# Bidirectional chunked recurrence layer with convolution branch, then spectral convolution layer

A Trainium2 kernel in Tile, and a series of changes to it. Each change is traced through the code, then its result is given.

The kernel loads tokens and modulation weights, normalises and transposes the input, and forms projections by three-term hi/lo matmuls in `mm3`. A loop of 12 stages, with the first two states' `light` and `heavy` and the first state's `solve` and `merge` ahead of it, prepares each context or latent state with `light`, `heavy`, `solve` and `merge`, then advances it in 64-token chunks with `chain_ctx` or `chain_lat`, forward and backward together. TensorE writes eight PSUM banks under the tags `mm0`, `mm1`, `at` (two slots), `zo` (two slots), `uh0` and `uh1`, while ScalarE and VectorE read them out into SBUF tiles such as `UV`, `O` and `H`. Tile orders engines through data dependencies and slot releases, and `pinned` adds edges that keep the chain's matmuls in written order. `finish` normalises the chain output and stores it to `ysp`, from which `outproj` and a second, DFT-based layer continue.

## The inputs

The reference program's inputs, by name, type and shape:

~~~text
x: float32 [1, 512, 1024]
c: float32 [1, 1024]
ctx: float32 [1, 256, 1024]
c_ctx: float32 [1024]
mod_w: float32 [2, 1024, 3072]
mod_b: float32 [2, 3072]
g_pre: float32 [2, 1024]
g_post: float32 [2, 1024]
ev_w_in: float32 [1, 1024, 8192]
ev_w_out: float32 [1, 2048, 1024]
ev_mu_rkv: float32 [1, 3, 1024]
ev_mu_wa: float32 [1, 2, 1024]
ev_w0: float32 [1, 2, 1024]
ev_w1: float32 [1, 2, 1024, 64]
ev_w2: float32 [1, 2, 64, 1024]
ev_a0: float32 [1, 2, 1024]
ev_a1: float32 [1, 2, 1024, 64]
ev_a2: float32 [1, 2, 64, 1024]
ev_k_k: float32 [1, 1024]
ev_k_a: float32 [1, 1024]
ev_r_k: float32 [1, 2, 16, 64]
ev_lnx_w: float32 [1, 1024]
ev_lnx_b: float32 [1, 1024]
ev_sc_w: float32 [1, 3, 1024]
od_w_in: float32 [1, 1024, 6144]
od_dw_w: float32 [1, 31, 2048]
od_dw_b: float32 [1, 2048]
od_ln_w: float32 [1, 2048]
od_ln_b: float32 [1, 2048]
od_w_out: float32 [1, 2048, 1024]
~~~

## The kernel

This version passes the check below. Parts that the changes do not touch are left out, as marked.

~~~python
import math
from contextlib import ExitStack, nullcontext
import concourse.bass as bass
import concourse.tile as tile
from concourse import mybir
from concourse._compat import with_exitstack
F32 = mybir.dt.float32
F32R = mybir.dt.float32r
AF = mybir.ActivationFunctionType
ALU = mybir.AluOpType
PSUM = bass.MemoryType.PSUM
DRAM = bass.MemoryType.DRAM
P = 128
D = 1024
KT = 8
SEQ = 512
CTX = 256
TOK = CTX + SEQ
NPAIR = 8
CH = 64
NCTX = CTX // CH
NLAT = SEQ // CH
NCH = NCTX + NLAT
EC = 2048
NDFT = 79
NPROD = 119
LIGHT_AFTER = ((0, None, 0), (None, 1, 4))
HEAVY_AFTER = ((3, None, 3, 2), (5, None, None, None))
CONV_AFTER = (0, 2, 7, 6)
PA_ORDER = ((0, 1), (1, 0), (1, 1), (0, 0))
HEAVY = ("ANB", "ANBV")
STAGE = ("KLSMVHvF", "OPLSMHF", "OSPLMHFC")
FILL_R = (0, 0, 2, 3, 4, 4, 4, 4)
FILL_Z = (0, 1, 1, 1, 3, 3, 3, 3)
ZR = (slice(0, 64), slice(64, 128))
KAPPA = math.exp(-0.5)
RMS_EPS = 1e-6
LN_EPS = 1e-5
GN_EPS = 64e-5
COLS = ([("c", 8), ("c_ctx", 8)],
# ... lines 41 to 45 left out
def kernel_body(ctx: ExitStack, tc: tile.TileContext, I: dict, out: bass.AP):
    nc = tc.nc
    V, S, G, T = nc.vector, nc.scalar, nc.gpsimd, nc.tensor
    def mm(o, lhsT, rhs, start, stop):
        env["pe"] = T.matmul(o, lhsT, rhs, start=start, stop=stop)
        return env["pe"]
    def mm3(o, ah, al, bh, bl, start, stop, go=mm):
        go(o, ah, bh, start, False)
        go(o, ah, bl, False, False)
        go(o, al, bh, False, stop)
    cp = ctx.enter_context(tc.tile_pool(name="cp", bufs=1))
    dp = ctx.enter_context(tc.tile_pool(name="dp", bufs=1, space=DRAM))
    def const(name, shape, dt=F32):
        return cp.tile(shape, dt, tag=name, name=name)
    ident = const("ident", [P, P])
    epsr = const("epsr", [P, 4])
    G.memset(epsr[:, 0:1], RMS_EPS)
# ... lines 63 to 65 left out
    G.memset(ones, 1.0)
    nc.sync.dma_start(ident, I["ident"])
    colsrc = {
        "g_pre0": I["g_pre"][0], "mod_b0": I["mod_b"][0], "c": I["c"][0], "c_ctx": I["c_ctx"],
# ... lines 70 to 83 left out
    def col(nm, j, n=1):
        gi, off, _ = colpos[nm]
        return colt[gi][:, off + j : off + j + n]
# ... lines 87 to 93 left out
    ysp = dp.tile([16, P, SEQ], F32, tag="ysp", name="ysp")
    psp = dp.tile([NPAIR, 4, P, SEQ], F32, tag="psp", name="psp")
    x1d = dp.tile([4, P, D], F32, tag="x1d", name="x1d")
    h0d = dp.tile([NPAIR, P, P], F32, tag="h0d", name="h0d")
    dwd = dp.tile([NPROD, EC], F32, tag="dwd", name="dwd")
    gvd = dp.tile([2, D], F32, tag="gvd", name="gvd")
    ps = ctx.enter_context(tc.tile_pool(name="ps", bufs=1, space=PSUM))
    w_in = I["ev_w_in"][0]
    wo = I["ev_w_out"][0]
    ORDER = list(range(8, 16)) + list(range(8))
    env = {"lo": V, "first": False}
    def bank(name, tag):
        return ps.tile([P, 512], F32, tag=tag, name=name, bufs=2 if tag in ("at", "zo") else 1)
    def hilo(src, raw, hi, lo, eng=nc.sync):
        if eng:
            eng.dma_start(raw if len(src.shape) == 2 else raw.rearrange("p (k c) -> p k c", c=src.shape[2]), src)
        else:
            raw = src
        S.copy(hi, raw)
        env["lo"].tensor_tensor(out=lo, in0=raw, in1=hi, op=ALU.subtract)
        return hi, lo
    def outproj(m0, tags, ks, held, early=lambda k: (None, None, None), between={}):
        acc = [[bank(f"o{m0 + m}{n}", tags[2 * m + n]) for n in range(2)] for m in range(2)]
        for k in ks:
            y, yr, ws = early(k)
            if y is None:
                y = op.tile([P, 512], F32R, tag="y", name=f"y{m0}_{k}", bufs=4)
# ... lines 121 to 123 left out
            else:
                if yr is None:
                    yr = op.tile([P, 256], F32, tag="yr", name=f"yr{m0}_{k}", bufs=4)
                hilo(ysp[k, :, m0 * P : m0 * P + 2 * P], yr, yh, yl)
            if k not in held:
                if ws is None:
                    ws = [op.tile([P, D], F32, tag="wr", name=f"wr{m0}_{k}", bufs=3)] + [
                        op.tile([P, D], F32R, tag="w", name=f"w{x}{m0}_{k}", bufs=6) for x in "hl"]
                held[k] = hilo(wo[k * P : (k + 1) * P, :], *ws)
            wh, wl = held[k]
            for m in range(2):
                ms = slice(m * P, (m + 1) * P)
                for n in range(2):
                    ns = slice(n * 512, n * 512 + 512)
                    mm3(acc[m][n], yh[:, ms], yl[:, ms], wh[:, ns], wl[:, ns], k == ks[0], k == ks[-1])
            if k in between:
                between[k]()
        return acc
    l0, rs = ExitStack(), ExitStack()
    flip = {"mm": 0, "at": 0}
    I32 = mybir.dt.int32
    RMAGIC = float(0x5F3759DF - (1 << 22) - (1 << 31))
    def ps_mm(name):
        flip["mm"] ^= 1
        return ps.tile([P, 512], F32, tag=f"mm{flip['mm']}", name=name)
    def ps_at(name):
        return ps.tile([P, 512], F32, tag="at", name=name, bufs=2)
    cvp = l0.enter_context(tc.tile_pool(name="cvp", bufs=1, reuse_waits="tile"))
    hlp = rs.enter_context(tc.tile_pool(name="hlp", bufs=1, reuse_waits="tile", side="right"))
    wp = rs.enter_context(tc.tile_pool(name="wp", bufs=2, reuse_waits="tile", side="right"))
    wk = l0.enter_context(tc.tile_pool(name="wk", bufs=1, reuse_waits="tile"))
    NBUF = {"tmp": 3, "bon": 3, "AR": 6, "BK": 2, "BKt": 4, "UV": 2, "E": 2, "PC0": 4, "PC1": 4, "rnq": 2,
            "H": 2}
    SIZE = {"AR": D, "BK": 1536, "BKt": D, "UV": 2 * D, "O": 768, "X": D, "E": 4 * D, "P": 528, "H": 256, "HP": 256,
            "h0": 256, "PC0": 8, "PC1": 8, "rnq": 48, "xtmp": 144}
    def w(tag, name, dt=F32):
        return wk.tile([P, SIZE.get(tag, 512)], dt, tag=tag, name=name, bufs=NBUF.get(tag, 1))
    def ch3(t, x=CH):
        return t.rearrange("p (c x) -> p c x", x=x)
    def small(name, shape):
        return cvp.tile(shape, F32, tag=name, name=name)
# ... lines 165 to 168 left out
    maskE = small("maskE", [P, 3, P])
    scm = small("scm", [P, NLAT * 66])
    sg = small("sg", [P, NLAT, 66])
    cx = small("cx", [P, NLAT, 66])
    Nt = small("Nt", [P, 16, 32])
    ss6 = small("ss6", [P, 16])
    mwB = [cvp.tile([P, SEQ], F32, tag=f"{t}{z}", name=f"mwb{t}{z}") for t in ("tanhl", "xal") for z in range(2)]
    lorl = []
    class Rows:
        def __init__(self, tiles):
            self.tiles = tiles
        def __getitem__(self, key):
            p, kt, c = key
            return self.tiles[kt // 4][p, kt % 4, c]
    hlat = tuple(Rows([hlp.tile([P, 4, SEQ], F32R, tag=t + "0", name=t + "0")]) for t in ("hlh", "hll"))
    mwH = [hlp.tile([P, 4, SEQ], F32, tag=t + "1", name="mw" + t) for t in ("hlh", "hll")]
    hlp.tile([P, 8], F32, tag="pad", name="padh")
# ... lines 186 to 189 left out
    uhs = [ps.tile([P, 512], F32, tag=f"uh{i}", name=f"uh{i}") for i in range(2)]
    half = {}
    def hc(nmh, j):
        return hcol[:, half[nmh] + j : half[nmh] + j + 1]
    def start():
        def rows(gi, eng):
            rw = w(("P", "k_", "v_", "r_")[gi], f"rows{gi}")
            n_all = 0
            for nm, n in COLS[gi]:
                src = colsrc[nm]
                while len(src.shape) > 1:
                    src = src.rearrange("a b -> (a b)" if len(src.shape) == 2 else "a b c -> (a b c)")
                eng.dma_start(rw[n_all : n_all + n, 0:P], src.rearrange("(a b) -> a b", b=P))
                n_all += n
            return rw, n_all
        def turn(gi, rw, n_all):
            pt = ps_at(f"rowsT{gi}")
            T.transpose(pt[:, :n_all], rw[:n_all, 0:P], ident[:n_all, :n_all])
            V.tensor_copy(colt[gi], pt[:, :n_all])
        turn(0, *rows(0, nc.scalar))
        S.activation(s2[:, :, 0], col("c", 0, 8), AF.Silu)
        S.activation(s2[:, :, 1], col("c_ctx", 0, 8), AF.Silu)
        dft = w("xtmp", "dft")[:31, :NPROD]
        tokt = [w("AR", f"tok{j}") for j in range(6)]
        for j in range(6):
            nc.sync.dma_start(tokt[j], I["ctx"][0, j * P : (j + 1) * P, :] if j < 2 else
                              I["x"][0, (j - 2) * P : (j - 1) * P, :])
        uvt = [w("UV", f"uvt{k}") for k in range(2)]
        mws = [E1[:, D * q : D * q + D] for q in range(4)] + [w("X", "mw4"), uvt[1][:, D : 2 * D], uvt[0][:, D : 2 * D]]
        mws = [t.rearrange("p (s c) -> p s c", s=2) for t in mws]
# ... lines 220 to 227 left out
        nc.gpsimd.dma_start(dft, I["dft"])
        whs = []
        for n in range(4):
            ns = slice(n * 512, n * 512 + 512)
            dww = w("lwh", "dww3") if n == 3 else cvp.tile([P, SEQ], F32, tag=("cg", "yb", "gz")[n], name=f"dww{n}")
            nc.gpsimd.dma_start(dww[:31], I["od_dw_w"][0, :, ns])
            pw = ps_mm(f"pwh{n}") if n % 2 else uhs[n // 2]
            mm(pw[:NPROD], dft, dww[:31], True, True)
            wh = w(("kk", "kd", "a", "lwl")[n], f"wh{n}")
            with tc.issue_after(sq_.ins):
                S.copy(wh[:NPROD], pw[:NPROD])
            whs.append((ns, wh))
        rws = [rows(gi, nc.gpsimd) for gi in (1, 2, 3)]
        mods = I["mod_w"][0, :, 0 : 2 * D].rearrange("p (s a c) -> p s a c", s=2, a=2)
        def mod_half(a, homes):
            mp = ps.tile([P, 512], F32, tag="zo", name=f"mp{a}", bufs=2)
            V.memset(mp, 0.0)
            mps = []
            for i in range(4):
                for kt in (2 * i, 2 * i + 1):
                    env["last"] = nc.sync.dma_start(mws[homes[kt]], mods[kt * P : (kt + 1) * P, :, a])
                go = pinned()
                for q in (2, 3, 0, 1):
                    kt = 2 * i + q // 2
                    with tc.high_priority() if q != 2 else nullcontext():
                        mp_ = go(mp[32 * q : 32 * q + 2, :], s2[:, kt, :], mws[homes[kt]][:, q % 2], i == 0, i == 3)
                mps.append(mp_.ins)
            return mp, mps
        def mod_cols(a, mp):
# ... lines 257 to 259 left out
            mt = ps.tile([P, 512], F32, tag="zo", name=f"mt{a}", bufs=2)
            for j in range(4):
                T.transpose(mt[:, j * P : (j + 1) * P], mrow[:, j * P : (j + 1) * P], ident)
            sl = slice(4 * a, 4 * a + 4)
            mc = modc0.rearrange("p (s k) b -> p s k b", s=2)[:, :, sl]
# ... lines 265 to 272 left out
        def turned(a, mps):
            for kt in range(4 * a, 4 * a + 4):
                for i, (j0, nj, o0) in enumerate(((0, 2, 1), (2, 4, 259))):
                    pt = ps_mm(f"xt{kt}{i}") if kt % 2 else uhs[i]
                    with tc.issue_after(mps[kt // 2]):
                        for j in range(nj):
                            T.transpose(pt[:, j * P : (j + 1) * P], tokt[j0 + j][:, kt * P : (kt + 1) * P], ident)
                    (V.tensor_copy if i else S.copy)(hp[kt][:, o0 : o0 + nj * P], pt[:, : nj * P])
        def made(a):
            for kt in range(4 * a, 4 * a + 4):
                for (z, n, d0) in ((1, CTX, 1), (0, SEQ, 259)):
                    hv = hp[kt][:, d0 : d0 + n]
                    dh_, dl_ = (hch, hcl) if z else hlat
                    S.activation(dh_[:, kt, :], hv, AF.Identity, scale=gsc0[:, kt, z : z + 1], bias=modc0[:, kt, z : z + 1])
                    if z == 0 and kt % 2:
                        S.activation(hv, hv, AF.Identity, scale=gsc0[:, kt, z : z + 1], bias=modc0[:, kt, z : z + 1])
                    else:
# ... lines 290 to 308 left out
        for h, t in zip(hlat, ("hlh", "hll")):
            h.tiles.append(hlp.tile([P, 4, SEQ], F32R, tag=t + "1", name=t + "1"))
# ... lines 311 to 324 left out
    def start_w1():
        w1 = []
        for x, tags in (("w", ("tmp", "tmp")), ("a", ("tmp", "r_"))):
            w1.append([w(t, f"{x}1{b}").rearrange("p (k z r) -> p k z r", k=4, z=2) for b, t in enumerate(tags)])
            for b in range(2):
# ... lines 330 to 337 left out
    def lora(hp, w1, between):
        pwl, pal = (ps.tile([P, 512], F32, tag="zo", name=n, bufs=2) for n in ("pwl", "pal"))
        pwc = ps_at("pwc")
        for kt in range(KT):
            h1 = hp[kt][:, 1:771]
            dh = w("AR", f"dh{kt}")[:, 0:770]
            V.tensor_tensor(out=dh, in0=hp[kt][:, 0:770], in1=hp[kt][:, 2:772], op=ALU.add)
            for (zi, pl) in ((0, pwl), (1, pal)):
# ... lines 346 to 354 left out
        lorl.extend([cvp.tile([P, SEQ], F32R, tag=f"{t}{z}", name=f"{t}{z}") for z in range(2)] for t in ("tanhl", "xal"))
# ... lines 356 to 365 left out
    def lo_for(nm):
        env["lo"] = V
    def w_half(src, name):
        raw = wp.tile([P, 512], F32, tag="wr", name="wr" + name, bufs=2)
        hi, lo = (wp.tile([P, 512], F32R, tag="w" + x, name=f"w{x}{name}", bufs=3) for x in "hl")
        with tc.high_priority() if env["first"] else nullcontext():
            return hilo(src, raw, hi, lo)
    def early_w(cb, raw):
        res = []
        for b in range(2):
            t = w("AR", f"wk1{b}", F32R)
            src = w_in[512 * b : 512 * b + 512, cb * P : (cb + 1) * P].rearrange("(k p) c -> p k c", p=P)
            res.append(hilo(src, raw[:, 512 * b : 512 * b + 512], t[:, 0:512], t[:, 512:1024]))
        return res
    def load_w(cb, name):
        lo_for(name)
        src = w_in[:, cb * P : (cb + 1) * P].rearrange("(k p) c -> p k c", p=P)
        return [w_half(src[:, 4 * b : 4 * b + 4, :], f"{name}{b}") for b in range(2)]
    def proj(wt, o, h):
        for kt in range(KT):
            ks = slice(kt % 4 * P, kt % 4 * P + P)
            wh, wl = wt[kt // 4]
            mm3(o, wh[:, ks], wl[:, ks], h[0][:, kt, :], h[1][:, kt, :], kt == 0, kt == KT - 1)
    def shifted(pl, res, p, which):
        j, n = which * 8 + p, pl.shape[1]
        S.activation(res, pl, AF.Copy, scale=omu[:, j : j + 1])
        V.scalar_tensor_tensor(out=res[:, 1:n], in0=pl[:, 0 : n - 1], scalar=hmu[:, j : j + 1],
                               in1=res[:, 1:n], op0=ALU.mult, op1=ALU.add)
        V.scalar_tensor_tensor(out=res[:, 0 : n - 1], in0=pl[:, 1:n], scalar=hmu[:, j : j + 1],
                               in1=res[:, 0 : n - 1], op0=ALU.mult, op1=ALU.add)
    def project(p, which, rc=None, between=None):
# ... lines 397 to 408 left out
        rl = cvp.tile([P, SEQ], F32, tag=tag, name="l" + nm)
        shifted(pl, rl, p, which)
        nc.gpsimd.dma_start(psp[p, which], rl)
    def state(lat, x):
        ps_ = [x] if lat else [2 * x, 2 * x + 1]
        m = SEQ // len(ps_)
        return {"lat": lat, "nm": ("l" if lat else "c") + str(x), "p": x,
                "parts": [(p, slice(j * m, (j + 1) * m)) for j, p in enumerate(ps_)]}
# ... lines 417 to 427 left out
    def prep_lat(p):
        st = state(True, p)
        st["H"] = w("h0", f"h0_{p}")[:, 0:P].rearrange("p (z x) -> p z x", z=2)
        for which in (1, 2, 0):
            t = w("rkv"[which] + "_", "rkv"[which] + st["nm"])
            nc.gpsimd.dma_start(t, psp[p, which])
            st["rkv"[which]] = t
        nc.gpsimd.dma_start(st["H"], h0d[p].rearrange("p (z x) -> p z x", z=2))
        return st
    def anchored(st, i):
        es = ExitStack()
        if st is not None and i is not None:
            for x in st["anc"][min(i, len(st["anc"]) - 1)]:
                es.enter_context(tc.issue_after(x))
        return es
    def rsqrt(y, hx, u):
        V.tensor_scalar(out=y.bitcast(I32), in0=hx.bitcast(I32), scalar1=-0.5, scalar2=RMAGIC, op0=ALU.mult, op1=ALU.add)
        for _ in range(3):
            V.tensor_tensor(out=u, in0=y, in1=y, op=ALU.mult)
            V.tensor_tensor(out=u, in0=u, in1=hx, op=ALU.mult)
            V.scalar_tensor_tensor(out=y, in0=u, scalar=1.5, in1=y, op0=ALU.subtract, op1=ALU.mult)
    def light(st, an=None, mid=None):
        la = LIGHT_AFTER[an is not None and an["lat"]]
        with anchored(an, la[0]):
            light0(st)
        for z in range(2):
            with anchored(an, la[z + 1]):
                lightz(st, z)
            if z == 0 and mid:
                mid()
# ... lines 458 to 477 left out
        def low_(i, z, name):
            pl = ps_at(name)
            if lat:
                mm(pl, lwh[:, i, z, :], lorl[i][z], True, False)
                mm(pl, lwl[:, i, z, :], lorl[i][z], False, True)
            else:
                rows = slice(64 * z, 64 * z + 64)
                for lw, (_, cs) in zip(lws, parts):
                    mm(pl[:, cs], lw[rows, i, :], lorc[i][rows, :], True, True)
            return pl
# ... lines 488 to 510 left out
    def buf(tag, st, z=0):
        key = (tag, st["lat"], st["p"] % 2, z)
        if key not in bufs:
            if tag == "E" and not st["lat"]:
                t = E1[:, st["p"] % 2 * 2 * D : st["p"] % 2 * 2 * D + 2 * D]
            else:
                t = w(tag, "%s%d%d%d" % key)
            bufs[key] = t.rearrange("p (h q x) -> p h q x", h=2, q=16) if tag == "E" else ch3(t, P)
        return bufs[key]
    def lightz(st, z):
# ... lines 521 to 540 left out
        PC = w(f"PC{z}", f"PC{nm}{z}")
# ... lines 542 to 556 left out
        AR = ch3(w("AR", f"AR{nm}{z}"), P)
        BK = ch3(w("BK", f"BK{nm}{z}"), 3 * CH)
# ... lines 559 to 565 left out
        else:
            V.scalar_tensor_tensor(out=AR[:, :, 0:CH], in0=kka, scalar=-1.0, in1=Pr[:, :, 0:CH],
                                   op0=ALU.mult, op1=ALU.mult)
            Pi = Pr[:, :, 1:65]
            V.tensor_tensor(out=AR[:, :, CH:], in0=ch3(r_), in1=Pi[:, :, ::-1] if z else Pi, op=ALU.mult)
        V.scalar_tensor_tensor(out=BK[:, :, ZR[1]], in0=ba, scalar=0.5, in1=iPr, op0=ALU.mult, op1=ALU.mult)
        V.tensor_tensor(out=BK[:, :, ZR[0]], in0=kdc, in1=iPr[:, :, ::-1] if z else iPr, op=ALU.mult)
        S.copy(BK[ZR[1], :, P:], BK[ZR[1], :, ZR[0]])
        st["AR"].append(AR)
        st["BK"].append(BK)
    def pinned(behind=()):
        prev = []
        def go(o, lhsT, rhs, start=True, stop=True, op=mm):
            e = op(o, lhsT, rhs, start, stop)
            if not prev:
                for x in behind:
                    tc.add_manual_dep(e.ins, x.ins.name,
                                      mybir.DependencyInfo(mybir.DependencyClass.Sync, mybir.DependencyReason.DATA),
                                      reason="both banks free")
            if prev:
                tc.add_manual_dep(e.ins, prev[-1].name,
                                  mybir.DependencyInfo(mybir.DependencyClass.NoSync, mybir.DependencyReason.DATA),
                                  reason="written order")
            prev[:] = [e.ins]
            return e
        return go
    def tr(o, a, idn, start, stop):
        return T.transpose(o, a, idn)
    def kb(BK, h, c):
        return BK[ZR[h], c, h * CH : h * CH + P]
    def heavy(st, an=None):
        ha = (None,) * 4 if an is None else HEAVY_AFTER[an["lat"]]
        lat, nm = st["lat"], st["nm"]
        UV = buf("UV", st)
        E = buf("E", st)
        st["UV"], st["E"], st["BKt"] = UV, E, [buf("BKt", st, z) for z in range(2)]
        def pa():
            for gi, (z, g) in enumerate(PA_ORDER if lat else ((0, 0), (1, 0))):
                with anchored(an, ha[gi if lat else 2 * gi]):
                    AR, BK = st["AR"][z], st["BK"][z]
                    m, x = (4, P) if lat else (8, CH)
                    c0 = m * g
                    pas = [ch3(ps_at(f"pa{nm}{z}{g}{h}"), x) for h in range(2)]
                    go = pinned(st["ev"] if lat else ())
                    st["ev"] = []
                    for c in range(m):
                        for h in (1, 0):
                            go(pas[h][:, c, :], kb(BK, h, c0 + c), AR[ZR[h], c0 + c, 0:x])
                    for h in range(2):
                        st["ev"].append(V.tensor_tensor(
                            out=E[:, h, z * NLAT + c0 : z * NLAT + c0 + m, :], in0=pas[h],
                            in1=maskE[:, z * (1 + h) : z * (1 + h) + 1, 0:x].to_broadcast([P, m, x]), op=ALU.mult))
        def pb():
            for z in range(2):
                pbs = [ch3(ps_at(f"pb{nm}{z}{h}")) for h in range(2)]
                go = pinned(st["ev"] if lat else ())
                st["ev"] = []
                for c in range(NLAT):
                    for h in (1, 0):
                        go(pbs[h][:, c, :], kb(st["BK"][z], h, c), ident[ZR[h], ZR[h]], op=tr)
                for h in range(2):
                    st["ev"].append(S.copy(st["BKt"][z][:, :, ZR[h]], pbs[h]))
        def nt():
            for h in range(2):
                for b in range(2):
                    rs = slice(64 * (1 - h) + 32 * b, 64 * (1 - h) + 32 * b + 32)
                    S.copy(Nt[rs], E[rs, h, :, 32 * b : 32 * b + 32])
        def pv():
            pv, v_ = ch3(ps_at(f"pv{nm}")), st["v"]
            for c in range(NLAT):
                for h in range(2):
                    mm(pv[ZR[h], c, :], v_[ZR[h], c * CH : (c + 1) * CH], ctr[ZR[h], ZR[h]], True, True)
            for z in range(2):
                for h in range(2):
                    src = pv[ZR[h]].rearrange("p (j c) x -> p j c x", j=2)
                    dst = UV[ZR[h], z * NLAT : (z + 1) * NLAT, ZR[h]].rearrange("p (j c) x -> p j c x", j=2)
                    S.copy(dst, src if lat or not z else src[:, :, ::-1, :])
        def po():
            if lat:
                bon = st["bon"]
                pb = ps_at("pbon" + nm)
                mm(pb, blk, bon, True, True)
                V.scalar_tensor_tensor(out=bon, in0=pb, scalar=0.5, in1=st["v"], op0=ALU.mult, op1=ALU.mult)
        st["po"], st["pv"] = po, pv
        for x in HEAVY[lat]:
            {"A": pa, "B": pb, "N": nt, "V": pv, "O": po}[x]()
    def solve(st):
        nm, E = st["nm"], st["E"]
        Xt = w("X", "X" + nm)
        X = Xt.rearrange("p (a b) -> p a b", b=32)
        Yt = w("Y", "Y" + nm)
        Y = Yt.rearrange("p (a b) -> p a b", b=16)
# ... lines 658 to 669 left out
    def merge(st):
        nm, E, Y = st["nm"], st["E"], st["Y"]
        R1, R2, Gs = (w(t, f"{t}m{nm}")[:, 0:512].rearrange("p (a b) -> p a b", b=32) for t in ("kd", "a", "P"))
        V.transpose(R1.rearrange("p q (c r) -> p c r q", r=2), Y.rearrange("p (a b) c -> p c a b", a=2))
        V.transpose(R2, R1)
        for z in range(2):
            for b in range(2):
                rs = slice(64 * z + 32 * b, 64 * z + 32 * b + 32)
                (V.tensor_copy if b else S.copy)(E[rs, 1 - z, :, 32 * b : 32 * b + 32], R1[rs])
        pg = px = uhs[1]
        top = [slice(64 * z, 64 * z + 32) for z in range(2)]
        low = [slice(64 * z + 32, 64 * z + 64) for z in range(2)]
        for q in range(16):
            for z in range(2):
                mm(pg[low[z], q * 32 : q * 32 + 32], E[top[z], 1 - z, q, 32:64], R2[top[z], q, :],
                   True, True)
        for z in range(2):
            (V.tensor_copy if z else S.copy)(Gs[low[z]], ch3(pg[low[z]], 32))
        for q in range(16):
            for z in range(2):
                mm(px[top[z], q * 32 : q * 32 + 32], Gs[low[z], q, :], R1[low[z], q, :], True, True)
        for z in range(2):
            (V.tensor_copy if z else S.copy)(E[top[z], 1 - z, :, 32:64], ch3(px[top[z]], 32))
    cmm = pinned()
    def chain_ctx(st, i):
        UV, E, BKt, AR, PC = (st[x] for x in ("UV", "E", "BKt", "AR", "PC"))
        nm, b, uh, H = st["nm"], st["p"], uhs[0], st.get("H")
        def four(t):
            return t[:, 0:256].rearrange("p (k x) -> p k x", x=CH)
        Hn = four(w("H", f"H{nm}_{i}"))
        st["H"] = Hn
        zo = ps.tile([P, 512], F32, tag="zo", name=f"zo{nm}_{i}", bufs=2)
        kzh = [(2 * z + j, z, 4 * j + (3 - i if z else i), h) for j in range(2) for z in range(2) for h in range(2)]
        zz, uz, u4 = four(zo), four(zo[:, 256:512]), four(uh)
        if i:
            for k, z, c, h in kzh[::-1]:
                cmm(zz[ZR[1 - h], k, :], AR[z][ZR[h], c, 0:CH], H[ZR[h], k, :], k == 3, False)
        for k, z, c, h in kzh:
            e_ = cmm(zz[ZR[1 - h], k, :], E[ZR[h], h, z * NLAT + c, :], UV[ZR[h], 4 * k + i, ZR[h]],
                     not i and k == 0, k == 3)
        Zs = four(cx.rearrange("p c x -> p (c x)"))
        S.copy(Zs, zz)
        for k, z, c, h in kzh:
            cmm(uz[ZR[1 - h], k, :], E[ZR[1 - h], h, z * NLAT + c, :], Zs[ZR[1 - h], k, :])
        for h in range(2):
            u_ = S.copy(UV[ZR[1 - h], i::4, ZR[h]], uz[ZR[1 - h]])
        for k, z, c, h in kzh[::-1]:
            cmm(u4[ZR[h], k, :], BKt[z][:, c, ZR[h]], UV[:, 4 * k + i, ZR[h]])
        def pc(k, i):
            return PC[k // 2][:, 4 * (1 - k % 2 if k // 2 else k % 2) + i :][:, 0:1]
        for k in range(4):
            if i == 0:
                h_ = V.tensor_scalar(out=Hn[:, k, :], in0=u4[:, k, :], scalar1=pc(k, i), scalar2=None, op0=ALU.mult)
            else:
                h_ = V.scalar_tensor_tensor(out=Hn[:, k, :], in0=u4[:, k, :], scalar=pc(k, i),
                                            in1=st["HP"][:, k, :], op0=ALU.mult, op1=ALU.add)
        st.setdefault("anc", []).append([e_.ins, u_.ins, h_.ins])
        if i == NCTX - 1:
            for j in range(2):
                nc.sync.dma_start(h0d[2 * b + j].rearrange("p (z x) -> p z x", z=2), Hn[:, j::2, :])
        else:
            st["HP"] = four(w("HP", f"HP{nm}_{i}"))
            for k in range(4):
                S.activation(st["HP"][:, k, :], Hn[:, k, :], AF.Copy, scale=pc(k, i + 1))
    def scale_H(st, H, i):
        t = w("HP", f"HP{st['nm']}_{i}")[:, 0:P].rearrange("p (z x) -> p z x", z=2)
        for z in range(2):
            S.activation(t[:, z, :], H[:, z, :], AF.Copy, scale=st["PC"][z][:, i : i + 1])
        return t
    def chain_lat(st, i):
        nm, p = st["nm"], st["p"]
        UV, E, BKt, AR, PC = st["UV"], st["E"], st["BKt"], st["AR"], st["PC"]
        uh, nch = ch3(uhs[0]), NLAT
        if i == 0:
            st["HP"] = scale_H(st, st["H"], 0)
            st["O"] = ch3(w("O", f"O{nm}"))
        H, HP = st["H"], st["HP"]
        cs = (i, nch - 1 - i)
        O = st["O"]
        zo = ps.tile([P, 4, CH], F32, tag="zo", name=f"zo{nm}_{i}", bufs=2)
        hz = [(h, z) for z in range(2) for h in range(2)]
        oc = (2, 3) if i < nch // 2 else (3, 2)
        for h, z in hz[::-1]:
            m0_ = cmm(zo[ZR[1 - h], z, :], AR[z][ZR[h], cs[z], 0:CH], H[ZR[h], z, :], z == 1, False)
        st.setdefault("anchor", []).append(m0_.ins)
        for h, z in hz:
            cmm(zo[ZR[1 - h], z, :], E[ZR[h], h, z * nch + cs[z], 0:CH], UV[ZR[h], z * nch + cs[z], ZR[h]],
                False, z == 1)
        Zs = O[:, 8 + 2 * (i % 2) : 10 + 2 * (i % 2), :]
        S.copy(Zs, zo[:, 0:2, :])
        for h, z in hz:
            cmm(uh[ZR[1 - h], z, :], E[ZR[1 - h], h, z * nch + cs[z], 0:CH], Zs[ZR[1 - h], z, :])
        for h, z in hz:
            cmm(zo[ZR[1 - h], oc[z], :], AR[z][ZR[h], cs[z], CH:], H[ZR[h], z, :], z == 0, False)
        for h in range(2):
            u_ = S.copy(UV[ZR[1 - h], i : 2 * nch - i : 2 * nch - 1 - 2 * i, ZR[h]], uh[ZR[1 - h], 0:2, :])
        h_ = None
        if i < nch - 1:
            for h, z in hz[::-1]:
                cmm(uh[ZR[h], 2 + z, :], BKt[z][:, cs[z], ZR[h]], UV[:, z * nch + cs[z], ZR[h]])
            Hn = w("H", f"H{nm}_{i}")[:, 0:P].rearrange("p (z x) -> p z x", z=2)
            for z in range(2):
                h_ = V.scalar_tensor_tensor(out=Hn[:, z, :], in0=uh[:, 2 + z, :],
                                            scalar=PC[z][:, i : i + 1], in1=HP[:, z, :], op0=ALU.mult, op1=ALU.add)
            st["H"] = Hn
            if i < nch - 2:
                st["HP"] = scale_H(st, Hn, i + 1)
        st.setdefault("anc", []).append([x.ins for x in (m0_, u_, h_) if x is not None])
        for h, z in hz:
            cmm(zo[ZR[1 - h], oc[z], :], E[:, h, z * nch + cs[z], CH:], UV[:, z * nch + cs[z], ZR[h]],
                False, z == 1)
        if i < nch // 2:
            S.copy(O[:, i : nch - i : nch - 1 - 2 * i, :], zo[:, 2:4, :])
        else:
            o = O[:, nch - 1 - i : i + 1 : 2 * i + 1 - nch, :]
            V.tensor_tensor(out=o, in0=zo[:, 2:4, :], in1=o, op=ALU.add)
    def gate(p, cb, nm):
        wt = load_w(cb + p, f"{nm}{p}")
        pz = ps_mm(f"p{nm}{p}")
        proj(wt, pz, hlat)
        g = cvp.tile([P, SEQ], F32, tag="gz", name=f"g{nm}{p}")
        S.activation(g, pz, AF.Tanh, scale=0.5)
        V.scalar_tensor_tensor(out=g, in0=g, scalar=1.0, in1=pz, op0=ALU.add, op1=ALU.mult)
        return g
    def finish(st):
        p, Osb = st["p"], st["O"]
        O3 = Osb[:, 0:8, :]
        sq = w("tmp", f"osq{p}")
        rw = wk.tile([P, 32], F32, tag="orq", name=f"orq{p}")
        S.activation(ch3(sq), O3, AF.Square)
        V.tensor_reduce(rw[:, 0:8], ch3(sq), mybir.AxisListType.X, ALU.add)
        V.tensor_scalar(out=rw[:, 0:8], in0=rw[:, 0:8], scalar1=0.5 / CH, scalar2=0.5 * GN_EPS, op0=ALU.mult, op1=ALU.add)
        rsqrt(rw[:, 8:16], rw[:, 0:8], rw[:, 16:24])
        V.tensor_tensor(out=O3, in0=O3, in1=rw[:, 8:16].unsqueeze(2).to_broadcast([P, 8, CH]), op=ALU.mult)
        po = ps.tile([P, 512], F32, tag="zo", name=f"po{p}", bufs=2)
        go = pinned()
        for c in range(NLAT):
            for h in range(2):
                go(po[ZR[h], c * CH : (c + 1) * CH], O3[ZR[1 - h], c, :], ident[ZR[1 - h], ZR[1 - h]])
        gz = w("tmp", f"gz{p}")
        nc.gpsimd.dma_start(gz, psp[p, 3])
        oT = st["bon"]
        V.scalar_tensor_tensor(out=oT, in0=po, scalar=hc("lnx_w", p), in1=oT, op0=ALU.mult, op1=ALU.add)
        V.scalar_tensor_tensor(out=oT, in0=oT, scalar=hc("lnx_b", p), in1=gz, op0=ALU.add, op1=ALU.mult)
        nc.gpsimd.dma_start(ysp[p], oT)
    def fill(p):
        project(p, 0)
        gz = gate(p, 24, "za")
        nc.gpsimd.dma_start(psp[p, 3], gz)
    def after(anchor):
        return tc.issue_after(anchor) if anchor is not None else nullcontext()
    def conv_branch(p, an=None):
        anchors = [None if an is None or x is None else an[x] for x in ((0, 2, 4, 6) if p == 7 else CONV_AFTER)]
        with after(anchors[0]):
            wt = load_w(40 + p, f"cg{p}")
            pcg = ps_mm(f"pcg{p}")
            proj(wt, pcg, hlat)
        cg = cvp.tile([P, SEQ], F32, tag="cg", name=f"cg{p}")
        S.copy(cg, pcg)
        with after(anchors[1]):
            wt = load_w(48 + p, f"xb{p}")
            pxb = ps_mm(f"pxb{p}")
            proj(wt, pxb, hlat)
        V.tensor_tensor(out=cx[:, :, 1:65], in0=ch3(pxb), in1=ch3(cg), op=ALU.mult)
        yb = cvp.tile([P, SEQ], F32, tag="yb", name=f"yb{p}")
        S.activation(ch3(yb), cx[:, :, 0:64], AF.Copy, scale=hc("sc_w", p))
        for j in (1, 2):
            V.scalar_tensor_tensor(out=ch3(yb), in0=cx[:, :, j : j + 64], scalar=hc("sc_w", 8 * j + p),
                                   in1=ch3(yb), op0=ALU.mult, op1=ALU.add)
        with after(anchors[2]):
            wt = load_w(32 + p, f"bg{p}")
            pbg = ps_mm(f"pbg{p}")
            proj(wt, pbg, hlat)
        V.tensor_tensor(out=yb, in0=pbg, in1=yb, op=ALU.mult)
# ... lines 844 to 855 left out
    def home(g, q):
        if g % 2:
            return mws[q]
        return mwB[q] if g < 8 else E1[:, 2 * D + 512 * q : 2 * D + 512 * q + 512]
    def rest():
        n = mv["n"]
        mv["n"] += 1
        if n:
            g = n - 1
            half_, kt = g // 8, g % 8
            if kt == 0:
                mv["acc"] = uhs[0] if half_ == 0 else ps.tile([P, 512], F32, tag="zo", name="mpb", bufs=2)
                V.memset(mv["acc"], 0.0)
            go = pinned()
            qs = (3, 2, 1, 0) if g % 2 else (0, 1, 2, 3)
            with tc.issue_after(env["pe"].ins):
                for q in qs:
                    with tc.high_priority() if q != qs[0] else nullcontext():
                        go(mv["acc"][32 * q : 32 * q + 2, :], s2[:, kt, :], home(g, q), kt == 0, kt == KT - 1)
            if kt == KT - 1:
                rested(half_, mv["acc"])
# ... lines 877 to 886 left out
    def rested(half_, acc):
        row = w("HP", f"mrow{half_}")
        mt = ps_at(f"mr{half_}")
        for b in range(2):
            S.copy(row, acc[:, 256 * b : 256 * b + 256])
            for j in range(2):
                T.transpose(mt[:, (2 * b + j) * P : (2 * b + j + 1) * P], row[:, j * P : (j + 1) * P], ident)
        src = mt.rearrange("p (j q x) -> p q j x", j=4, q=4)[:, :, :, 0]
        for dst, u0, n, bias in (((gate0, 0, 2, col("mod_b0", 16, 8)), (modc1[:, 0:8], 2, 2, col("mod_b1", 0, 8)))
# ... lines 896 to 900 left out
    def fills(x):
        for p in range(8):
            if FILL_R[p] == x:
                project(p, 0)
            if FILL_Z[p] == x:
                gz = gate(p, 24, "za")
                nc.gpsimd.dma_start(psp[p, 3], gz)
    sts = [prep_ctx(0, rest)]
    whs, behind = first_w["spectra"]
    with tc.issue_after(behind):
        for ns, wh in whs:
            d_ = nc.gpsimd.dma_start(dwd[0 : NPROD - 1, ns], wh[: NPROD - 1])
            tc.add_manual_dep(d_.ins, behind.name,
                              mybir.DependencyInfo(mybir.DependencyClass.Sync, mybir.DependencyReason.DATA),
# ... lines 915 to 917 left out
    env["first"] = True
    light(sts[0], mid=lambda: sts.append(prep_ctx(1, rest, kinds=(1,), inner=rest, js=(0,))))
    prep_ctx(1, rest, st=sts[1], kinds=(1,), inner=rest, js=(1,))
    heavy(sts[0])
# ... lines 922 to 930 left out
    for s in range(12):
# ... lines 932 to 942 left out
        for x in STAGE[(s >= 2) + (s >= 4)]:
# ... lines 944 to 966 left out
            elif x == "C":
                conv_branch(s - 3, st["anchor"])
                if s == 10:
                    rs.close()
                    op = rs.enter_context(tc.tile_pool(name="op", bufs=1, reuse_waits="tile", side="right"))
# ... lines 972 to 1007 left out
    op.tile([P, 8], F32, tag="pad", name="pado")
    l0.close()
    with ExitStack() as l1:
        lp = l1.enter_context(tc.tile_pool(name="lp", bufs=1, reuse_waits="tile"))
        BUFS = {"wz": 4, "wa": 10, "wb": 10, "pt": 2, "xr": 8, "a": 4, "pr": 4, "raw": 3}
        def lt(tag, name, dt=F32):
            return (lq if tag in ("xr", "pr") else lp).tile([P, 512 if tag in ("a", "pr") else D], dt, tag=tag, name=name,
                                                            bufs=BUFS[tag])
        def split(src, name, tag):
            raw = lt("raw", name + "r")
            return hilo(src, raw, *(lt(tag, name + x, F32R) for x in "hl"))
        def big(name, shape, dt=F32):
            return lp.tile(shape, dt, tag=name, name=name)
        def dense(name):
            flip["mm"] = (flip["mm"] + 1) % 4
            return bank(name, ("mm0", "mm1", "uh0", "uh1")[flip["mm"]])
        def rstd(ssq, eps):
            r_ = S.activation(ssq[:, 2:3], ssq[:, 2:3], AF.Sqrt, bias=epsr[:, eps : eps + 1], scale=1.0 / D)
            V.reciprocal(ssq[:, 3:4], ssq[:, 2:3])
            return r_
        def gate_rows(layer):
            g = lq.tile([P, D], F32, tag="gg", name="gg1") if layer else lt("wz", "gg0")
            nc.gpsimd.dma_start(g, gvd[layer].unsqueeze(0).to_broadcast([P, D]))
            return g
        def post(m, pss, gg):
            xr = lt("wz", f"x{m}")
            nc.gpsimd.dma_start(xr, I["x"][0, m * P : (m + 1) * P, :])
            ssq = lp.tile([P, 4], F32, tag="ssq", name=f"ssqa{m}", bufs=4)
            t = lp.tile([P, D], F32, tag="pt", name=f"pta{m}", bufs=2)
# ... lines 1037 to 1047 left out
        def norm(m, x1):
            ssq = lp.tile([P, 4], F32, tag="ssq", name=f"ssqb{m}", bufs=4)
            xn = lp.tile([P, D], F32, tag="pt", name=f"xn{m}", bufs=2)
# ... lines 1051 to 1082 left out
        def rows(m):
            norm(m, post(m, acc0[m], gg))
# ... lines 1085 to 1092 left out
            def forward():
                px = [bank(f"px{n}{m}{s}", "zo") for s in range(2)]
                for s in range(2):
                    tp(px[s][:NPROD], dfh, ahl[s], True, False)
                for s in range(2):
                    tp(px[s][:NPROD], dfl, ahl[s], False, True)
                for s in range(2):
                    V.scalar_tensor_tensor(out=pr[s][:NPROD], in0=px[s][:NPROD], scalar=dbe[:, 0:1],
                                           in1=What[:, n * 512 : n * 512 + 512], op0=ALU.add, op1=ALU.mult)
            def back():
                pc = bank(f"pc{n}{m}", "at")
                for b in range(2):
                    bs = slice(256 * b, 256 * b + 256)
                    for s in range(2):
                        tp(pc[64 * s : 64 * s + 64, bs], dinv, pr[s][:NPROD, bs])
                cr = cres[m][n // 2][:, (n % 2) * 512 : (n % 2) * 512 + 512]
                S.copy(cr, pc)
                V.bn_stats(stats[:, m, n, :], cr)
# ... lines 1111 to 1114 left out
        def weights(n):
            for part, tag in ((1, "wa"), (0, "wb")):
                for kt in range(0, KT, 2):
                    c0 = part * EC + n * 512
                    src = w1_in[kt * P : (kt + 2) * P, c0 : c0 + 512].rearrange("(a p) c -> p a c", p=P)
                    w = split(src, f"wc{n}{part}{kt}", tag)
                    for q in range(2):
                        ws[part, kt + q] = [t[:, q * 512 : q * 512 + 512] for t in w]
# ... lines 1123 to 1154 left out
        lq = rs.enter_context(tc.tile_pool(name="lq", bufs=1, reuse_waits="tile", side="right"))
        What = lq.tile([NPROD, EC], F32, tag="What", name="What")
# ... lines 1157 to 1167 left out
        for m in range(4):
            mv = lp.tile([P, 4], F32, tag="mv", name=f"mv{m}", bufs=2)
# ... lines 1170 to 1204 left out
        lq.tile([P, 8], F32, tag="pad", name="padq")
# ... lines 1206 to 1208 left out
        ssqs = [lp.tile([P, 4], F32, tag="ssq", name=f"ssqc{m}", bufs=4) for m in range(4)]
        svs = [lp.tile([P, 2, 512], F32, tag="pt", name=f"sv{q}", bufs=2) for q in range(2)]
        KEEP = 4
        for n in range(2):
            sl = slice(n * 512, n * 512 + 512)
            acc = [dense(f"f{n}{m}") if n == 0 else bank(f"f{n}{m}", ("at", "zo")[m // 2]) for m in range(4)]
            wf = {}
            def go(j, m):
                yh, yl = ys[j]
                ms = slice(m * P, (m + 1) * P)
                wh, wl = (t[:, (j % 2) * 512 : (j % 2) * 512 + 512] for t in wf[j // 2])
                mm3(acc[m], yh[:, ms], yl[:, ms], wh, wl, j == 0, j == 15)
# ... lines 1221 to 1247 left out
def _consts():
# ... lines 1249 to 1257 left out
    for h in range(2):
        k, b = (slice(64 * x, 64 * x + 64) for x in (h, 1 - h))
        m[:, h, 0, :64] = np.tile(i < j, (2, 1))
        m[:, h, 0, 64:] = np.tile(i <= j, (2, 1))
# ... lines 1262 to 1295 left out
_INS = ["x", "c", "ctx", "c_ctx", "mod_w", "mod_b", "g_pre", "g_post", "ev_w_in", "ev_w_out", "ev_mu_rkv",
        "ev_mu_wa", "ev_w0", "ev_w1", "ev_w2", "ev_a0", "ev_a1", "ev_a2", "ev_k_k", "ev_k_a", "ev_r_k",
        "ev_lnx_w", "ev_lnx_b", "ev_sc_w", "od_w_in", "od_dw_w", "od_dw_b", "od_ln_w", "od_ln_b", "od_w_out"]
def kernel(**inputs):
# ... lines 1300 to 1308 left out
    for name, a in every.items():
        a = _np.ascontiguousarray(a)
        arrays[f"in_{name}_dram"] = a
        aps[name] = nc.dram_tensor(f"in_{name}_dram", a.shape, _mybir.dt.from_np(a.dtype), kind="ExternalInput").ap()
    out = nc.dram_tensor("out_0_dram", (1, SEQ, D), F32, kind="ExternalOutput").ap()
# ... lines 1314 to 1318 left out
~~~

## The check

Each version is built for the chip and then run in the instruction-level simulator with its race detector on. The run must end, and the outputs must be finite and agree with the reference within bounds. A version can fail by a data race (a PSUM bank conflict among them), a semaphore race, a deadlock, NaN or inf, wrong values, a read of memory that it has not written, or a refusal by the build. The simulator fills memory that was never written with NaN and refuses most reads of bytes that still belong to an earlier tile. Tile gives a tile its slot at its first write; tiles of one tag take their slots in the order in which the code first writes them, while other ready work may be reordered; a deadlock over slots is found when the kernel is built.

## Change 1, to the kernel above

~~~diff
--- before.py
+++ after.py
@@ -140,12 +140,15 @@
                 between[k]()
         return acc
     l0, rs = ExitStack(), ExitStack()
-    flip = {"mm": 0, "at": 0}
+    flip = {"mm": 0, "at": 0, "zo": 0}
     I32 = mybir.dt.int32
     RMAGIC = float(0x5F3759DF - (1 << 22) - (1 << 31))
     def ps_mm(name):
         flip["mm"] ^= 1
         return ps.tile([P, 512], F32, tag=f"mm{flip['mm']}", name=name)
+    def ps_zo(name):
+        flip["zo"] = (flip["zo"] + 1) % 3
+        return ps.tile([P, 512], F32, tag="uh1" if flip["zo"] == 2 else "zo", name=name, bufs=1 if flip["zo"] == 2 else 2)
     def ps_at(name):
         return ps.tile([P, 512], F32, tag="at", name=name, bufs=2)
     cvp = l0.enter_context(tc.tile_pool(name="cvp", bufs=1, reuse_waits="tile"))
@@ -676,7 +679,7 @@
             for b in range(2):
                 rs = slice(64 * z + 32 * b, 64 * z + 32 * b + 32)
                 (V.tensor_copy if b else S.copy)(E[rs, 1 - z, :, 32 * b : 32 * b + 32], R1[rs])
-        pg = px = uhs[1]
+        pg = px = ps_zo("mg" + nm)
         top = [slice(64 * z, 64 * z + 32) for z in range(2)]
         low = [slice(64 * z + 32, 64 * z + 64) for z in range(2)]
         for q in range(16):
@@ -698,19 +701,28 @@
             return t[:, 0:256].rearrange("p (k x) -> p k x", x=CH)
         Hn = four(w("H", f"H{nm}_{i}"))
         st["H"] = Hn
-        zo = ps.tile([P, 512], F32, tag="zo", name=f"zo{nm}_{i}", bufs=2)
-        kzh = [(2 * z + j, z, 4 * j + (3 - i if z else i), h) for j in range(2) for z in range(2) for h in range(2)]
+        def at(i):
+            return [(2 * z + j, z, 4 * j + (3 - i if z else i), h) for j in range(2) for z in range(2) for h in range(2)]
+        def values(i):
+            st["zo"] = zo = ps_zo(f"zo{nm}_{i}")
+            return [(lambda k=k, z=z, c=c, h=h: cmm(four(zo)[ZR[1 - h], k, :], E[ZR[h], h, z * NLAT + c, :],
+                                                    UV[ZR[h], 4 * k + i, ZR[h]], k == 0, not i and k == 3))
+                    for k, z, c, h in at(i)]
+        if i == 0:
+            for go in values(0):
+                e_ = go()
+        zo, kzh = st["zo"], at(i)
         zz, uz, u4 = four(zo), four(zo[:, 256:512]), four(uh)
         if i:
             for k, z, c, h in kzh[::-1]:
-                cmm(zz[ZR[1 - h], k, :], AR[z][ZR[h], c, 0:CH], H[ZR[h], k, :], k == 3, False)
-        for k, z, c, h in kzh:
-            e_ = cmm(zz[ZR[1 - h], k, :], E[ZR[h], h, z * NLAT + c, :], UV[ZR[h], 4 * k + i, ZR[h]],
-                     not i and k == 0, k == 3)
+                e_ = cmm(zz[ZR[1 - h], k, :], AR[z][ZR[h], c, 0:CH], H[ZR[h], k, :], False, k == 0)
         Zs = four(cx.rearrange("p c x -> p (c x)"))
         S.copy(Zs, zz)
+        ahead = values(i + 1) if i < NCTX - 1 else []
         for k, z, c, h in kzh:
             cmm(uz[ZR[1 - h], k, :], E[ZR[1 - h], h, z * NLAT + c, :], Zs[ZR[1 - h], k, :])
+            if ahead:
+                ahead.pop(0)()
         for h in range(2):
             u_ = S.copy(UV[ZR[1 - h], i::4, ZR[h]], uz[ZR[1 - h]])
         for k, z, c, h in kzh[::-1]:
@@ -746,21 +758,29 @@
         H, HP = st["H"], st["HP"]
         cs = (i, nch - 1 - i)
         O = st["O"]
-        zo = ps.tile([P, 4, CH], F32, tag="zo", name=f"zo{nm}_{i}", bufs=2)
         hz = [(h, z) for z in range(2) for h in range(2)]
         oc = (2, 3) if i < nch // 2 else (3, 2)
-        for h, z in hz[::-1]:
-            m0_ = cmm(zo[ZR[1 - h], z, :], AR[z][ZR[h], cs[z], 0:CH], H[ZR[h], z, :], z == 1, False)
+        def values(i):
+            st["zo"] = zo = ch3(ps_zo(f"zo{nm}_{i}"))
+            cs = (i, nch - 1 - i)
+            return [(lambda h=h, z=z: cmm(zo[ZR[1 - h], z, :], E[ZR[h], h, z * nch + cs[z], 0:CH],
+                                          UV[ZR[h], z * nch + cs[z], ZR[h]], z == 0, False)) for h, z in hz]
+        if i == 0:
+            for go in values(0):
+                go()
+        zo, on = st["zo"], ch3(ps_zo(f"on{nm}_{i}"))
+        for z in (1, 0):
+            for h in range(2):
+                m0_ = cmm(zo[ZR[1 - h], z, :], AR[z][ZR[h], cs[z], 0:CH], H[ZR[h], z, :], False, z == 0)
+                cmm(on[ZR[1 - h], oc[z], :], AR[z][ZR[1 - h], cs[z], CH:], H[ZR[1 - h], z, :], z == 1, False)
         st.setdefault("anchor", []).append(m0_.ins)
-        for h, z in hz:
-            cmm(zo[ZR[1 - h], z, :], E[ZR[h], h, z * nch + cs[z], 0:CH], UV[ZR[h], z * nch + cs[z], ZR[h]],
-                False, z == 1)
         Zs = O[:, 8 + 2 * (i % 2) : 10 + 2 * (i % 2), :]
         S.copy(Zs, zo[:, 0:2, :])
+        ahead = values(i + 1) if i < nch - 1 else []
         for h, z in hz:
             cmm(uh[ZR[1 - h], z, :], E[ZR[1 - h], h, z * nch + cs[z], 0:CH], Zs[ZR[1 - h], z, :])
-        for h, z in hz:
-            cmm(zo[ZR[1 - h], oc[z], :], AR[z][ZR[h], cs[z], CH:], H[ZR[h], z, :], z == 0, False)
+            if ahead:
+                ahead.pop(0)()
         for h in range(2):
             u_ = S.copy(UV[ZR[1 - h], i : 2 * nch - i : 2 * nch - 1 - 2 * i, ZR[h]], uh[ZR[1 - h], 0:2, :])
         h_ = None
@@ -776,13 +796,12 @@
                 st["HP"] = scale_H(st, Hn, i + 1)
         st.setdefault("anc", []).append([x.ins for x in (m0_, u_, h_) if x is not None])
         for h, z in hz:
-            cmm(zo[ZR[1 - h], oc[z], :], E[:, h, z * nch + cs[z], CH:], UV[:, z * nch + cs[z], ZR[h]],
-                False, z == 1)
+            cmm(on[ZR[h], oc[z], :], E[:, h, z * nch + cs[z], CH:], UV[:, z * nch + cs[z], ZR[h]], False, z == 1)
         if i < nch // 2:
-            S.copy(O[:, i : nch - i : nch - 1 - 2 * i, :], zo[:, 2:4, :])
+            S.copy(O[:, i : nch - i : nch - 1 - 2 * i, :], on[:, 2:4, :])
         else:
             o = O[:, nch - 1 - i : i + 1 : 2 * i + 1 - nch, :]
-            V.tensor_tensor(out=o, in0=zo[:, 2:4, :], in1=o, op=ALU.add)
+            V.tensor_tensor(out=o, in0=on[:, 2:4, :], in1=o, op=ALU.add)
     def gate(p, cb, nm):
         wt = load_w(cb + p, f"{nm}{p}")
         pz = ps_mm(f"p{nm}{p}")
@@ -801,11 +820,11 @@
         V.tensor_scalar(out=rw[:, 0:8], in0=rw[:, 0:8], scalar1=0.5 / CH, scalar2=0.5 * GN_EPS, op0=ALU.mult, op1=ALU.add)
         rsqrt(rw[:, 8:16], rw[:, 0:8], rw[:, 16:24])
         V.tensor_tensor(out=O3, in0=O3, in1=rw[:, 8:16].unsqueeze(2).to_broadcast([P, 8, CH]), op=ALU.mult)
-        po = ps.tile([P, 512], F32, tag="zo", name=f"po{p}", bufs=2)
+        po = ps_zo(f"po{p}")
         go = pinned()
         for c in range(NLAT):
             for h in range(2):
-                go(po[ZR[h], c * CH : (c + 1) * CH], O3[ZR[1 - h], c, :], ident[ZR[1 - h], ZR[1 - h]])
+                go(po[ZR[h], c * CH : (c + 1) * CH], O3[ZR[h], c, :], ident[ZR[h], ZR[h]])
         gz = w("tmp", f"gz{p}")
         nc.gpsimd.dma_start(gz, psp[p, 3])
         oT = st["bon"]
~~~

This change rotates the merge, chain and `finish` PSUM tiles over the two `zo` slots and `uh1` through `ps_zo`, issues the next step's `values` matmuls early, and gives the latent outputs their own tile `on`. Two things are to be checked: whether each `ps_zo` tile finds its slot released without a circular wait, and whether the new start flags and partition halves keep every sum in `zo` and `on` correct.

`ps_zo` steps `flip["zo"]` through 1, 2, 0, giving the tags `zo`, `uh1`, `zo`, so call n + 3 repeats the tag of call n. A latent step owns two calls, its `zo` and its `on`. From step 1, three calls before `on` stands the previous step's `zo`, read by `S.copy(Zs, zo[:, 0:2, :])`; three before the next `zo` stands the previous `on`, read into `O`. A context step's `zo`, `pg` and `po` take one call each and are drained by their own reads. Every slot wait points backward.

`values` starts at `z == 0` or `k == 0`, the first matmul into each 64-partition half. By the Trainium skill's PSUM page this clears the bank's bits on those quadrants, so further columns overwrite and the `H` terms add. `on` starts at `z == 1`, first in `for z in (1, 0)`.

Half `ZR[1 - h]` of `zo` comes from row tile h, that of the `H` term in `on` from row tile 1 - h, in separate banks, so the interleaved pair shares no bank quadrant. Both terms put head h of `on` at `ZR[h]`, where `finish` reads `O3[ZR[h], c, :]`.

Verdict: it passes the check.

Result: the version passed the check.

## Change 2, on top of change 1

~~~diff
--- before.py
+++ after.py
@@ -146,9 +146,6 @@
     def ps_mm(name):
         flip["mm"] ^= 1
         return ps.tile([P, 512], F32, tag=f"mm{flip['mm']}", name=name)
-    def ps_zo(name):
-        flip["zo"] = (flip["zo"] + 1) % 3
-        return ps.tile([P, 512], F32, tag="uh1" if flip["zo"] == 2 else "zo", name=name, bufs=1 if flip["zo"] == 2 else 2)
     def ps_at(name):
         return ps.tile([P, 512], F32, tag="at", name=name, bufs=2)
     cvp = l0.enter_context(tc.tile_pool(name="cvp", bufs=1, reuse_waits="tile"))
@@ -679,7 +676,7 @@
             for b in range(2):
                 rs = slice(64 * z + 32 * b, 64 * z + 32 * b + 32)
                 (V.tensor_copy if b else S.copy)(E[rs, 1 - z, :, 32 * b : 32 * b + 32], R1[rs])
-        pg = px = ps_zo("mg" + nm)
+        pg = px = uhs[1]
         top = [slice(64 * z, 64 * z + 32) for z in range(2)]
         low = [slice(64 * z + 32, 64 * z + 64) for z in range(2)]
         for q in range(16):
@@ -704,7 +701,7 @@
         def at(i):
             return [(2 * z + j, z, 4 * j + (3 - i if z else i), h) for j in range(2) for z in range(2) for h in range(2)]
         def values(i):
-            st["zo"] = zo = ps_zo(f"zo{nm}_{i}")
+            st["zo"] = zo = ps.tile([P, 512], F32, tag="zo", name=f"zo{nm}_{i}", bufs=2)
             return [(lambda k=k, z=z, c=c, h=h: cmm(four(zo)[ZR[1 - h], k, :], E[ZR[h], h, z * NLAT + c, :],
                                                     UV[ZR[h], 4 * k + i, ZR[h]], k == 0, not i and k == 3))
                     for k, z, c, h in at(i)]
@@ -761,18 +758,18 @@
         hz = [(h, z) for z in range(2) for h in range(2)]
         oc = (2, 3) if i < nch // 2 else (3, 2)
         def values(i):
-            st["zo"] = zo = ch3(ps_zo(f"zo{nm}_{i}"))
+            st["zo"] = zo = ps.tile([P, 4, CH], F32, tag="zo", name=f"zo{nm}_{i}", bufs=2)
             cs = (i, nch - 1 - i)
             return [(lambda h=h, z=z: cmm(zo[ZR[1 - h], z, :], E[ZR[h], h, z * nch + cs[z], 0:CH],
                                           UV[ZR[h], z * nch + cs[z], ZR[h]], z == 0, False)) for h, z in hz]
         if i == 0:
             for go in values(0):
                 go()
-        zo, on = st["zo"], ch3(ps_zo(f"on{nm}_{i}"))
+        zo = st["zo"]
         for z in (1, 0):
             for h in range(2):
                 m0_ = cmm(zo[ZR[1 - h], z, :], AR[z][ZR[h], cs[z], 0:CH], H[ZR[h], z, :], False, z == 0)
-                cmm(on[ZR[1 - h], oc[z], :], AR[z][ZR[1 - h], cs[z], CH:], H[ZR[1 - h], z, :], z == 1, False)
+                cmm(zo[ZR[1 - h], oc[z], :], AR[z][ZR[1 - h], cs[z], CH:], H[ZR[1 - h], z, :], False, False)
         st.setdefault("anchor", []).append(m0_.ins)
         Zs = O[:, 8 + 2 * (i % 2) : 10 + 2 * (i % 2), :]
         S.copy(Zs, zo[:, 0:2, :])
@@ -796,12 +793,12 @@
                 st["HP"] = scale_H(st, Hn, i + 1)
         st.setdefault("anc", []).append([x.ins for x in (m0_, u_, h_) if x is not None])
         for h, z in hz:
-            cmm(on[ZR[h], oc[z], :], E[:, h, z * nch + cs[z], CH:], UV[:, z * nch + cs[z], ZR[h]], False, z == 1)
+            cmm(zo[ZR[h], oc[z], :], E[:, h, z * nch + cs[z], CH:], UV[:, z * nch + cs[z], ZR[h]], False, z == 1)
         if i < nch // 2:
-            S.copy(O[:, i : nch - i : nch - 1 - 2 * i, :], on[:, 2:4, :])
+            S.copy(O[:, i : nch - i : nch - 1 - 2 * i, :], zo[:, 2:4, :])
         else:
             o = O[:, nch - 1 - i : i + 1 : 2 * i + 1 - nch, :]
-            V.tensor_tensor(out=o, in0=on[:, 2:4, :], in1=o, op=ALU.add)
+            V.tensor_tensor(out=o, in0=zo[:, 2:4, :], in1=o, op=ALU.add)
     def gate(p, cb, nm):
         wt = load_w(cb + p, f"{nm}{p}")
         pz = ps_mm(f"p{nm}{p}")
@@ -820,7 +817,7 @@
         V.tensor_scalar(out=rw[:, 0:8], in0=rw[:, 0:8], scalar1=0.5 / CH, scalar2=0.5 * GN_EPS, op0=ALU.mult, op1=ALU.add)
         rsqrt(rw[:, 8:16], rw[:, 0:8], rw[:, 16:24])
         V.tensor_tensor(out=O3, in0=O3, in1=rw[:, 8:16].unsqueeze(2).to_broadcast([P, 8, CH]), op=ALU.mult)
-        po = ps_zo(f"po{p}")
+        po = ps.tile([P, 512], F32, tag="zo", name=f"po{p}", bufs=2)
         go = pinned()
         for c in range(NLAT):
             for h in range(2):
~~~

This change removes `ps_zo`, returns merge to `uhs[1]`, and keeps the latent step's values and outputs together in one two-slot `zo` tile while the next step's `values` still run early. Two things are to be checked: whether two `zo` slots suffice for consecutive steps beside `mpb` and `po` without a circular wait, and whether the start in `values` leaves the `oc[z]` columns' written-bits clear for their first matmul.

A latent `zo` now lives until the closing read of `zo[:, 2:4, :]`, and `values(i + 1)` takes the second slot during step i. The tile for step i + 2 is first written in step i + 1, behind that closing read of step i, which waits on nothing later. `po` is drained into `oT`, `mpb` by `rested`. Two slots close no circle among these.

`values` starts at `z == 0` in each 64-partition half, clearing the bank's bits there, and then sets only column blocks 0 and 1. Blocks 2 and 3 are clear, so the first `oc[z]` matmul overwrites and `E` by `UV` adds. By the written-bits alone, the sums are sound.

What breaks is the pair inside `for z in (1, 0)`. At z = 1, h = 0 the first matmul reads `AR[1]` at partitions 0–63, the second at partitions 64–127. Both write partitions 64–127 of one `zo` bank, at blocks 1 and 3. `pinned` links the two only by a `NoSync` edge, and no semaphore separates them. The Trainium skill's PSUM page names two row tiles writing one bank quadrant as a collision, so step 0 races.

Verdict: it fails with a data race.

Result: the version failed with a data race.

~~~text
PsumBankConflict: PSUM bank conflict (core 0): PE WRITE(zol0_0_5357) and the earlier PE WRITE(zol0_0_5357) both use PSUM bank 7, partitions 64-95, and nothing orders them: the earlier instruction is PE instruction #2508 and engine PE is only synchronized with PE instructions through #2463. PSUM collision: two Tensor Engine matmuls from different row tiles (stationary operands at SBUF partitions 0 and 64, tiling mode 64x64) write the same PSUM bank quadrant (partitions 64-127 and 64-127) without ordering. The PE array runs different row tiles of one tiling mode concurrently; on trn2 this is NRT error 1004 (PSUM_COLLISION) at 4 or more fp32 columns per matmul and silently wrong sums at 1-2 columns. Order the two with a semaphore wait, or put them on different banks. (neuron-cc's scheduler fences such pairs, in a pass concourse does not run; Tile serializes the accesses to each PSUM bank.)
[cut]
~~~

## Change 3, on top of change 1

~~~diff
--- before.py
+++ after.py
@@ -704,7 +704,7 @@
         def at(i):
             return [(2 * z + j, z, 4 * j + (3 - i if z else i), h) for j in range(2) for z in range(2) for h in range(2)]
         def values(i):
-            st["zo"] = zo = ps_zo(f"zo{nm}_{i}")
+            st["zo"] = zo = ps.tile([P, 512], F32, tag="zo", name=f"zo{nm}_{i}", bufs=2)
             return [(lambda k=k, z=z, c=c, h=h: cmm(four(zo)[ZR[1 - h], k, :], E[ZR[h], h, z * NLAT + c, :],
                                                     UV[ZR[h], 4 * k + i, ZR[h]], k == 0, not i and k == 3))
                     for k, z, c, h in at(i)]
~~~

This change makes `values` in `chain_ctx` allocate directly from the two-slot `zo` tag instead of `ps_zo`, leaving the other `ps_zo` callers as they are. Two things are to be checked: whether the early first write of the next step's `zo` can always get a slot while the current `zo` and `mpb` are live, and whether the shifted `flip["zo"]` rotation gives merge, `chain_lat` and `finish` slots that get released.

In step i of `chain_ctx`, `ahead = values(i + 1)` first writes its tile between the `uz` matmuls, while the current `zo` waits for the `u_` copies. That is two `zo` tiles. The tile for step i + 2 needs the slot of step i, whose `u_` copies wait on step i's `uz` matmuls, all earlier in `cmm` order. `mpb` is filled by `rest` and copied out by `rested`; the printed lines that pass `rest` on stand before `heavy(sts[0])`, and a chain reads the `st["E"]` that `heavy` sets. So, by the printed lines, both slots serve the chain.

`flip["zo"]` now advances once per merge and `finish` and twice per latent step. Whatever the phase, the tags run `zo`, `uh1`, `zo` and repeat after three calls. Three calls before `on` stands the previous `zo`, read by `S.copy(Zs, zo[:, 0:2, :])`; three before the next `zo` stands the previous `on`, read into `O`. Merge drains its tile into `Gs` and `E`, `finish` into `oT`, and the context tiles end at `u_`. Each slot is released by earlier work.

Verdict: it passes the check.

Result: the version passed the check.
